# A change to a kernel

A Trainium2 kernel in raw Bass. Each change is traced through the code before it is run; then its result is given, and at the end why.

## The inputs

From the reference program:

~~~python
D_MODEL = 1024
BATCH = 1
SEQ = 256
DEPTH = 1
CHUNK = 64
DN_HEADS = 8
DN_HEAD_DIM = 64
DN_WIDTH = DN_HEADS * DN_HEAD_DIM
CONV_WIDTH = 4
POOL_GROUPS = 4
POOL_WINDOWS = (2, 4, 8, 16)
POOL_WIDTH = D_MODEL // 2
POOL_GROUP_DIM = POOL_WIDTH // POOL_GROUPS
N_BRANCH = 2
IN_WIDTH = 3 * DN_WIDTH + DN_WIDTH + 2 * DN_HEADS + POOL_WIDTH + N_BRANCH * D_MODEL
N_EXPERTS = 32
TOP_K = 4
D_FF = D_MODEL
SWIGLU_LIMIT = 7.0
SWIGLU_ALPHA = 1.702
NORM_EPS = 1e-6
kernel_name = "hybrid_deltanet_pool_moe_block"
_drawn_inputs = setup_inputs
def setup_inputs(seed: int = 0) -> dict:
    key = jax.random.key(seed)
    ks = jax.random.split(key, 24)
    f32 = jnp.float32
    nrm = lambda k, shape, s: jax.random.normal(k, shape, f32) * s
    dt = jnp.exp(jax.random.uniform(ks[4], (DEPTH, DN_HEADS), f32,
                                    math.log(1e-3), math.log(1e-1)))
    return {
        "x": jax.random.normal(ks[0], (BATCH, SEQ, D_MODEL), f32),
        "g_mix": 1.0 + nrm(ks[1], (DEPTH, D_MODEL), 0.02),
        "w_in": nrm(ks[2], (DEPTH, D_MODEL, IN_WIDTH), D_MODEL ** -0.5),
        "conv_w": nrm(ks[3], (DEPTH, CONV_WIDTH, 3 * DN_WIDTH), CONV_WIDTH ** -0.5),
        "a_log": jnp.log(jax.random.uniform(ks[5], (DEPTH, DN_HEADS), f32, 1.0, 16.0)),
        "dt_bias": dt + jnp.log(-jnp.expm1(-dt)),
        "dn_norm": 1.0 + nrm(ks[6], (DEPTH, DN_HEAD_DIM), 0.02),
        "w_up_a": nrm(ks[7], (DEPTH, DN_WIDTH, D_MODEL), DN_WIDTH ** -0.5),
        "pool_w": nrm(ks[8], (DEPTH, POOL_GROUPS, POOL_GROUP_DIM, POOL_GROUP_DIM), POOL_GROUP_DIM ** -0.5),
        "pool_scale": 1.0 + nrm(ks[9], (DEPTH, POOL_WIDTH), 0.02),
        "w_up_b": nrm(ks[10], (DEPTH, POOL_WIDTH, D_MODEL), POOL_WIDTH ** -0.5),
        "w_out": nrm(ks[11], (DEPTH, D_MODEL, D_MODEL), D_MODEL ** -0.5),
        "g_ffn": 1.0 + nrm(ks[12], (DEPTH, D_MODEL), 0.02),
        "w_router": nrm(ks[13], (DEPTH, D_MODEL, N_EXPERTS), D_MODEL ** -0.5),
        "b_router": nrm(ks[14], (DEPTH, N_EXPERTS), 0.01),
        "w_gate_up": nrm(ks[15], (DEPTH, N_EXPERTS, D_MODEL, 2 * D_FF), D_MODEL ** -0.5),
        "b_gate_up": nrm(ks[16], (DEPTH, N_EXPERTS, 2 * D_FF), 0.01),
        "w_down": nrm(ks[17], (DEPTH, N_EXPERTS, D_FF, D_MODEL), D_FF ** -0.5),
        "b_down": nrm(ks[18], (DEPTH, N_EXPERTS, D_MODEL), 0.01),
        "g_final": 1.0 + nrm(ks[19], (D_MODEL,), 0.02),
    }
def setup_inputs(seed=0):
    import zlib
    import numpy as np
    out = dict(_drawn_inputs(seed))
    spreads = {}
    factors = {'dn_norm': 2.827,
     'b_gate_up': 8.0,
     'b_down': 24.017,
     'g_final': 23.0,
     'pool_scale': 3.717,
     'b_router': 3.071}
    for name, (base, spread) in spreads.items():
        noise = np.random.default_rng([zlib.crc32(name.encode()), seed]).standard_normal(out[name].shape)
        drawn = base * np.exp(spread * noise) if base else spread * noise
        out[name] = __import__('jax').numpy.asarray(drawn.astype(out[name].dtype))
    for name, factor in factors.items():
        out[name] = (out[name] * factor).astype(out[name].dtype)
    return out
~~~

## The kernel

This version passes the check below. Parts that the changes do not touch are left out, as marked.

~~~python
from contextlib import ExitStack
import concourse.bass as bass
import numpy as np
from concourse import mybir
F32 = mybir.dt.float32
I32 = mybir.dt.int32
ALU = mybir.AluOpType
ACT = mybir.ActivationFunctionType
AX = mybir.AxisListType
P = 128
D = 1024
L = 256
TT = L // P
KD = D // P
HEADS, HD = 8, 64
HP = HEADS // 2
C = 64
NCH = L // C
SLOTS = HP * NCH
HALF = SLOTS // 2
DN = HEADS * HD
TAPS = 4
POOLS = (2, 4, 8, 16)
UPAD = 16
E = 32
# ... lines 26 to 28 left out
EPS = 1e-6
# ... lines 30 to 32 left out
GU_UNITS = KD
WD_UNITS = F // P // 2
LEVELS = (2, 4, 8, 16, 32)
# ... lines 36 to 42 stand in the diff
PARAMS, _at = {}, 0
for _n, _w in (("conv", 12 * TAPS), ("dn", 1), ("pscale", 4), ("alog", HEADS), ("dtb", HEADS),
# ... lines 45 to 49 left out
def const_table():
# ... lines 51 to 66 left out
    put("upper", e >= c)
    put("m1", (c % 2 == 1) & (e == c - 1))
# ... lines 69 to 74 stand in the diff
K0, Q0, V0, Z0, BA0, U0, GA0 = DN, 0, 2 * DN, 3 * DN, 4 * DN, 4 * DN + 16, 4 * DN + 16 + D // 2
GB0 = GA0 + D
# ... lines 77 to 85 stand in the diff
    n = WUSE.index((kind, i))
    dve = kind in W_ON_DVE
    return n, sum((k in W_ON_DVE) == dve for k, _ in WUSE[:n + 1])
JOBS = ([(n, h) for n in ("KT", "VT", "KK", "KQ", "AT") for h in (0, 1)]
# ... lines 90 to 93 left out
        + [(n, h) for n in ("WT", "U") for h in (0, 1)]
        + [("O", 0), ("DS", 0), ("WS", 1), ("O", 1), ("DS", 1), ("WS", 2), ("O", 2), ("DS", 2),
# ... lines 96 to 112 stand in the diff
    jobs(("KQ", 0), ("KQ", 1), ("AT", 0), ("AT", 1))
    filler(2)
# ... lines 115 to 123 left out
    for n in range(NCH):
# ... lines 125 to 128 left out
        if n < NCH - 1:
            jobs(("DS", n))
            filler()
# ... lines 132 to 139 stand in the diff
def on_act(job):
    return job[0][0:2] in ("KT", "VT", "AT", "TN", "NT", "WT", "U", "O")
def act_number(job):
    return sum(on_act(j) for j in JOBS[:JOB[job] + 1])
def build_program(nc, x, consts, params, w_in, pool_w, w_up_a, w_up_b, w_out, w_router,
                  w_gate_up, b_gate_up, w_down, b_down, g_final, out):
    with ExitStack() as ctx:
        def sb(name, shape, dt=F32):
            return ctx.enter_context(nc.sbuf_tensor(name, shape, dt))
        def sem(name):
            return ctx.enter_context(nc.semaphore(name))
        ps = ctx.enter_context(nc.psum_tensor("ps", [P, 8, 512], F32))
        ring = sb("ring", [P, GU_UNITS + WD_UNITS, UNIT])
        cst = sb("cst", [P, NCONST])
# ... lines 154 to 167 stand in the diff
        flag = sb("flag", [1, 2], I32)
        scr = ring[:, 0:GU_UNITS, :].rearrange("p u n -> p (u n)")
# ... lines 170 to 173 left out
        kT, qT, vT = cq[:, 0:4], cq[:, 4:8], cq[:, 8:12]
        o += 12 * L
        def slots(at):
            return scr[:, at:at + SLOTS * C].rearrange("p (s n) -> p s n", s=SLOTS)
        Kb, kd, vtok, F1, F2, A, qkT, egr = (slots(o + i * SLOTS * C) for i in range(8))
# ... lines 179 to 186 stand in the diff
        sg = zT[:, 0:2, :]
        zsig = F1.rearrange("p s n -> p (s n)").rearrange("p (b n) -> p b n", b=HP)
# ... lines 189 to 191 left out
        oT = kT
        S, Sg, vnew = state[:, 0], state[:, 1], state[:, 2]
        upa = ring[:, GU_UNITS:GU_UNITS + 2, :].rearrange("p u n -> p (u n)").rearrange(
            "p (k n) -> p k n", k=4)
# ... lines 196 to 202 stand in the diff
        selw = mo[:, 5888:6144].rearrange("p (t n) -> p t n", t=TT)
        sel = mo[:, 6144:6272].rearrange("p (t n) -> p t n", t=TT)
# ... lines 205 to 208 left out
        rt = mo[:, 7168:8192]
        h2T = hT
# ... lines 211 to 215 left out
        def cc(name):
            a, w = CONSTS[name]
            return cst[:, a:a + w]
        def pp(name):
# ... lines 220 to 225 stand in the diff
        av, ab, sp_, gtok, beta_t = (sm[:, 16 + 16 * i:32 + 16 * i].rearrange("p (t h) -> p t h", t=TT)
# ... lines 227 to 229 left out
        x_landed = [sem(f"x_landed{t}") for t in range(TT)]
        tables_landed = sem("tables_landed")
        small_landed = sem("small_landed")
        w_landed = [sem(f"w_landed{s}") for s in range(W_SLOTS)]
        upa_landed, upb_landed, wout_landed = sem("upa_landed"), sem("upb_landed"), sem("wout_landed")
# ... lines 235 to 237 left out
        ss_ready, var_sqrt, rstd_ready = sem("ss_ready"), sem("var_sqrt"), sem("rstd_ready")
        xn_ready, xT_done, hT_ready = sem("xn_ready"), sem("xT_done"), sem("hT_ready")
        w_done, w_act, w_dve = sem("w_done"), sem("w_act"), sem("w_dve")
        conv_ready, sig_ready, silu_ready = sem("conv_ready"), sem("sig_ready"), sem("silu_ready")
        sq_ready, sumsq_done, norm_sqrt, normed = (sem("sq_ready"), sem("sumsq_done"),
                                                   sem("norm_sqrt"), sem("normed"))
# ... lines 244 to 246 left out
        rows_done, rows_exp, rows_diff, f_exp, f_ready = (sem("rows_done"), sem("rows_exp"),
                                                          sem("rows_diff"), sem("f_exp"), sem("f_ready"))
        dn_pe, dn_dve, dn_act = sem("dn_pe"), sem("dn_dve"), sem("dn_act")
# ... lines 250 to 256 stand in the diff
            sem("soft_in"), sem("soft_exp"), sem("mask_ready"), sem("count_done"), sem("route_ready"))
# ... lines 258 to 261 left out
        gu_landed = [sem(f"gu_landed{u}") for u in range(GU_UNITS)]
# ... lines 263 to 278 left out
        def flat_banks(first, n):
            return ps[:, first:first + 2, :].rearrange("p b m -> p (b m)").rearrange(
                "p (s n) -> p s n", n=n)
# ... lines 282 to 287 left out
        def chunk(a, n):
            return a.rearrange("p (hp n) c -> p hp n c", hp=HP)[:, :, n, :]
# ... lines 290 to 321 stand in the diff
            def load_unit_wd(e, u):
# ... lines 323 to 325 left out
                        "a (k p) n -> p (a k) n", p=P)).then_inc(wd_landed[u], 16)
# ... lines 327 to 335 stand in the diff
            sp.wait_ge(w_done, wuse("ua", 3)[0] + 1)
            for u in range(WD_UNITS):
                load_unit_wd(0, u)
            def load_expert(i, e):
                sp.wait_ge(bias_used, i)
                load_bias(e)
                for k in range(GU_UNITS):
                    sp.wait_ge(gu_used, GU_UNITS * (i - 1) + k + 1)
# ... lines 344 to 361 left out
        def _(pe):
            def bank_free(kind, i):
                n = wuse(kind, i)[0]
                if n >= 2:
                    k2, i2 = WUSE[n - 2]
                    pe.wait_ge(w_dve if k2 in W_ON_DVE else w_act, wuse(k2, i2)[1])
                return n % 2
            def project(g, b):
                bank = bank_free("in", g)
                if b == 0:
# ... lines 372 to 378 stand in the diff
            def job(name, h):
# ... lines 380 to 384 left out
                if name in ("WS", "O", "DS"):
# ... lines 386 to 397 left out
                    for hp in range(HP):
                        for q in range(2):
                            r = slice(q * C, (q + 1) * C)
                            o_ = banks[q][:, hp * C:(hp + 1) * C]
# ... lines 402 to 405 left out
                            else:
                                if n:
                                    pe.matmul(o_, S[r, hp], chunk(egr, n)[r, hp], start=True, stop=False)
                                mm = pe.matmul(o_, vn[r, hp], chunk(qkT, n)[r, hp], start=n == 0, stop=True)
# ... lines 410 to 419 stand in the diff
                    pe.wait_ge(cols_ready, 1)
                if name == "KQ":
                    pe.wait_ge(normed, 2 * HP)
                if name == "AT":
                    after_job(pe, ("KK", h))
                if name[0] == "M":
                    pe.wait_ge(base_ready, 2 * (h + 1))
                    pe.wait_ge(lt_ready, 2 * LEVELS.index(int(level)) + h + 1)
# ... lines 428 to 436 left out
                for s in range(HALF):
                    sl = h * HALF + s
                    hp, n = sl // NCH, sl % NCH
# ... lines 440 to 464 left out
                project(g, 1)
# ... lines 466 to 476 stand in the diff
                for k in range(KD):
# ... lines 478 to 484 left out
            for t in range(TT):
                for r in range(2):
                    n = 2 * t + r
                    for q in range(2):
                        for i, (m, v) in enumerate(((tri, gtok), (ident, beta_t), (ones_blk, gtok))):
                            o_ = ps[q * C:(q + 1) * C, 6, 64 + 16 * i:80 + 16 * i].rearrange(
# ... lines 491 to 494 left out
            mm.then_inc(cols_done, 1)
# ... lines 496 to 501 stand in the diff
                    for q in range(2):
# ... lines 503 to 515 left out
            for what, *which in ORDER:
# ... lines 517 to 520 left out
                elif what == "pool":
# ... lines 522 to 527 left out
                    mm.then_inc(w_done, 1)
                elif what == "ub":
                    if which[0] == 0:
                        pe.wait_ge(upb_landed, 16)
                        pe.wait_ge(w_act, wuse("pool", 1)[1])
# ... lines 533 to 550 stand in the diff
                    pe.wait_ge(mix_ready, k // 2 + 1)
# ... lines 552 to 577 stand in the diff
                mm = pe.transpose(ps[0:E, 6, 128 + t * P:128 + (t + 1) * P], comb[:, t, 0:E], ident)
# ... lines 579 to 660 left out
        def _(dve):
            steps = [0]
            def step(ins):
                steps[0] += 1
                ins.then_inc(dve_step, 1)
                dve.wait_ge(dve_step, steps[0])
            def add_scaled(o_, a, s, b, o0=ALU.mult, o1=ALU.add):
# ... lines 668 to 682 stand in the diff
                    dve.wait_ge(xT_done, 2 * t + h + 1)
                    dve.tensor_tensor(
                        hT[:, 4 * h:4 * h + 4, t * P:(t + 1) * P],
                        ps[:, 2 + 2 * t + h, :].rearrange("p (k n) -> p k n", k=4),
                        bc(pp("gmix")[:, 4 * h:4 * h + 4], P), ALU.mult).then_inc(hT_ready, 1)
            conv = pp("conv").rearrange("p (b j) -> p b j", b=12)
            def convolve(g):
                dve.wait_ge(w_act, g + 1)
                if g == 0:
                    dve.wait_ge(pads_zeroed, 1)
                for b in (2 * g, 2 * g + 1):
                    step(dve.tensor_scalar(cq[:, b], cpad[:, b, 1:1 + L], conv[:, b, 0:1], None, ALU.mult))
                    for j in range(1, TAPS):
                        ins = add_scaled(cq[:, b], cpad[:, b, 1 + j:1 + j + L], conv[:, b, j:j + 1], cq[:, b])
                        if j < TAPS - 1:
                            step(ins)
                    ins.then_inc(conv_ready, 1)
            def silu(g):
# ... lines 701 to 712 stand in the diff
            step(dve.tensor_tensor(av, bav[:, :, HEADS:], rep(pp("dtb"), TT), ALU.add))
            add_scaled(ab, av, -1.0, av, ALU.mult, ALU.max).then_inc(ba_read, 1)
# ... lines 715 to 719 left out
            add_scaled(gtok, sp_, -1.0, rep(ea, TT), ALU.mult, ALU.mult).then_inc(g_ready, 1)
            dve.wait_ge(g_ready, 1)
            for t in range(TT):
                ins = dve.tensor_tensor(gtri[:, t], rep(tri, HEADS), bc(gtok[:, t], P), ALU.mult)
# ... lines 724 to 726 left out
            dve.tensor_copy(sm[:, 112:160], ps[:, 6, 64:112]).then_inc(cols_ready, 1)
# ... lines 728 to 730 left out
            convolve(3)
# ... lines 732 to 739 stand in the diff
                                   bc(colG, C), ALU.subtract))
            dve.tensor_scalar(F2, diff, 0.0, None, ALU.min).then_inc(rows_diff, 1)
            dve.tensor_scalar(F1, diff, 0.0, None, ALU.max).then_inc(rows_diff, 1)
# ... lines 743 to 752 stand in the diff
                kind = name.rstrip("0123456789")
                dve.wait_ge(dn_pe, JOB[(name, h)] + 1)
                if kind == "WT" and h == 0:
                    dve.wait_ge(lt_ready, 2 * len(LEVELS))
# ... lines 757 to 762 left out
                elif kind in ("WS", "DS"):
                    for q in range(2):
                        r = slice(q * C, (q + 1) * C)
                        v = banks[q][:, 0:HP * C].rearrange("p (s n) -> p s n", n=C)
                        if kind == "WS":
                            ins = dve.tensor_tensor(vnew[r], chunk(U, h)[r], v, ALU.subtract)
                        elif h == 0:
                            ins = dve.tensor_copy(S[r], v)
                        else:
                            ins = dve.tensor_tensor(S[r], Sg[r], v, ALU.add)
                    if kind == "DS":
                        ins.then_inc(s_ready, 1)
                        dve.wait_ge(s_ready, h + 1)
                        ins = dve.tensor_tensor(Sg, S, bc(egl.rearrange("p (hp n) -> p hp n", hp=HP)[
                            :, :, h + 1], C), ALU.mult)
                else:
                    for q in range(2):
# ... lines 780 to 784 left out
                        else:
                            ins = dve.tensor_tensor((A if kind == "KK" else qkT)[r, sl], v,
                                                    (F1 if kind == "KK" else F2)[r, sl], ALU.mult)
                ins.then_inc(dn_dve, 1)
            def gated(kind, i):
# ... lines 790 to 799 stand in the diff
            dve.wait_ge(f_ready, 2)
# ... lines 801 to 825 stand in the diff
                v = xs[:, t, c * 512:(c + 1) * 512]
# ... lines 827 to 846 stand in the diff
            top = rt[:, 192:208].rearrange("p (t e) -> p t e", t=TT)
            soft = rt[:, 224:288].rearrange("p (t e) -> p t e", t=TT)
            den = rt[:, 288:290]
            where = rt[:, 320:384].rearrange("p (t e) -> p t e", t=TT)
            dve.memset(rt[:, 480:488], MARK)
            dve.memset(pos[:, :, NPOS - 1:NPOS], -1.0)
            dve.memset(comb[:, :, NPOS - 1:NPOS], 0.0)
# ... lines 854 to 861 stand in the diff
                step(dve.tensor_copy(top[:, t, TOP_K:8], rt[:, 484:488]))
                step(dve.match_replace(out=left[:, t], in_to_replace=top[:, t], in_values=logit[:, t],
                                       imm_value=GONE))
                ins = dve.tensor_tensor(mask[:, t], logit[:, t, 0:E], left[:, t, 0:E], ALU.is_gt)
# ... lines 866 to 871 left out
            for t in range(TT):
# ... lines 873 to 883 stand in the diff
                    ins = dve.tensor_scalar(sel[:, t], cc("iota")[:, 0:CAP], pos[:, t, bass.ds(i, 1)], None,
# ... lines 885 to 891 left out
            def empty_gather(i):
                dve.wait_ge(turned, i + 1)
                for c in range(2):
                    ins = dve.tensor_tensor(
# ... lines 896 to 926 left out
            for t in range(TT):
# ... lines 928 to 930 left out
                dve.tensor_tensor_reduce(out=junk, in0=xs[:, t], in1=xs[:, t], scale=1.0, scalar=0.0,
                                         op0=ALU.mult, op1=ALU.add,
                                         accum_out=ssx[:, t:t + 1]).then_inc(ssf_ready, 1)
                dve.wait_ge(f_sqrt, t + 1)
                dve.reciprocal(rstd[:, t:t + 1], rstd[:, t:t + 1]).then_inc(rstd_ready, 1)
                dve.wait_ge(rstd_ready, t + 1)
                add_scaled(xn2[:, t], xs[:, t], rstd[:, t:t + 1], gfin, ALU.mult, ALU.mult).then_inc(fin_ready, 1)
        @block.scalar
        def _(act):
            fn = act.activation
# ... lines 941 to 948 stand in the diff
                    w_act, 1)
            def sigmoid(g):
                act.wait_ge(conv_ready, 2 * g + 2)
                act.wait_ge(silu_ready, g)
                fn(sg, cq[:, 2 * g:2 * g + 2], ACT.Sigmoid).then_inc(sig_ready, 1)
            def square(i):
# ... lines 955 to 964 stand in the diff
            fn(ab, ab, ACT.Exp, scale=-1.0).then_inc(act_step, 1)
            fn(ea, pp("alog"), ACT.Exp)
            act.wait_ge(act_step, 1)
            fn(ab, ab, ACT.Ln, bias=1.0).then_inc(sp_exp, 1)
# ... lines 969 to 978 left out
            fn(egl, colL, ACT.Exp).then_inc(cols_exp, 1)
# ... lines 980 to 986 stand in the diff
            fn(egr, flat_banks(4, C), ACT.Exp).then_inc(rows_exp, 1)
            fn(F2, F2, ACT.Exp).then_inc(f_exp, 1)
            act.wait_ge(rows_diff, 2)
            fn(F1, F1, ACT.Exp, scale=-1.0).then_inc(f_exp, 1)
# ... lines 991 to 994 left out
            for what, *which in ORDER:
                if what == "job" and on_act(tuple(which)):
                    name, h = which
                    act.wait_ge(dn_pe, JOB[(name, h)] + 1)
                    kind = name.rstrip("0123456789")
# ... lines 1000 to 1009 left out
                elif what == "in" and which[1] == 1:
                    g = which[0]
                    kind = GROUPS[g][0]
                    n = wuse("in", g)[0]
                    act.wait_ge(w_done, n + 1)
                    v = ps[:, n % 2, :].rearrange("p (b n) -> p b n", b=2)
                    at = 2 * sum(k == kind for k, _ in GROUPS[:g])
                    if kind == "u":
                        ins = copy(ub[:, 0, at:at + 2, UPAD:], v)
                    elif kind == "z":
                        copy(zT[:, at:at + 2], v)
# ... lines 1021 to 1028 stand in the diff
                    i = which[0]
                    n = wuse("pool", i)[0]
                    act.wait_ge(w_done, n + 1)
                    if i == 0:
                        act.wait_ge(pooled_ready, 4)
                    for b in range(2):
                        g = 2 * i + b
                        ins = fn(ub[:, 1, g, UPAD:], ps[:, n % 2, b * L:(b + 1) * L], ACT.Copy,
                                 scale=pp("pscale")[:, g:g + 1])
                    ins.then_inc(w_act, 1)
# ... lines 1039 to 1051 stand in the diff
            act.wait_ge(combT_done, 1)
            copy(combT, ps[0:E, 6, 128:128 + L]).then_inc(combT_ready, 1)
# ... lines 1054 to 1057 left out
            def expert(i):
                act.wait_ge(gmin_ready, i + 1)
                fn(sig, gmin, ACT.Sigmoid, scale=ALPHA).then_inc(gate_sig, 1)
# ... lines 1061 to 1080 left out
        def _(pool):
            steps = [0]
            def step(ins):
                steps[0] += 1
                ins.then_inc(pool_step, 1)
                pool.wait_ge(pool_step, steps[0])
# ... lines 1087 to 1106 left out
            for h in range(2):
                for src, jobname, m, o_ in ((A, "KK", "m1", T), (AT, "AT", "m1t", TTm)):
                    after_job(pool, (jobname, h))
                    step(tt(hslots(o_, h), hslots(src, h), rep(cc(m), HALF), ALU.mult))
                    tt(hslots(o_, h), rep(eye, HALF), hslots(o_, h), ALU.subtract).then_inc(base_ready, 1)
            for n, b in enumerate(LEVELS):
                for h in range(2):
# ... lines 1114 to 1120 stand in the diff
                u, s2, W = ub[:, 0], ub[:, 1], UPAD + L
# ... lines 1122 to 1125 left out
                inv = cc("inv").rearrange("p (g n) -> p g n", g=4)
# ... lines 1127 to 1164 left out
~~~

## The check

Each version is built for the chip and then run in the instruction-level simulator with its race detector on. The run must end, and the outputs must be finite and agree with the reference within bounds. A version can fail by a data race, a semaphore race, a deadlock, NaN or inf, wrong values, a read of memory that it has not written, or a refusal by the build. The simulator fills memory that was never written with NaN and refuses most reads of bytes that still belong to an earlier tile.

## Change 1, to the kernel above

~~~diff
--- before.py
+++ after.py
@@ -36,7 +36,8 @@
 CONSTS, _at = {}, 0
 for _n, _w in (("ident", P), ("tri", P), ("ones_blk", P), ("ones", P), ("before", P), ("iota", P),
                ("eye", C), ("lower", C), ("upper", C), ("m1", C), ("m1t", C),
-               ("lt2", C), ("lt4", C), ("lt8", C), ("lt16", C), ("lt32", C), ("inv", 4 * UPAD)):
+               ("lt2", C), ("lt4", C), ("lt8", C), ("lt16", C), ("lt32", C), ("inv", 4 * UPAD),
+               ("head_sum", HP * HEADS), ("head_row", HP * P)):
     CONSTS[_n] = (_at, _w)
     _at += _w
 NCONST = _at
@@ -69,6 +70,10 @@
     put("m1t", (e % 2 == 1) & (c == e - 1))
     for b in LEVELS:
         put(f"lt{b}", ((e // b) % 2 == 1) & (c // b == e // b - 1))
+    for hp in range(HP):
+        a, at = CONSTS["head_sum"][0] + hp * HEADS, CONSTS["head_row"][0] + hp * P
+        t[:, a:a + HEADS] = np.arange(HEADS)[None, :] == 2 * hp + r
+        t[:, at:at + P] = p == 2 * hp + j // C
     tok = np.arange(UPAD)
     put("inv", np.concatenate([1.0 / np.minimum(tok + 1, w) for w in POOLS])[None, :])
     return t
@@ -77,9 +82,9 @@
 GROUPS = ([("k", K0), ("k", K0 + 256), ("q", Q0), ("q", Q0 + 256), ("v", V0), ("v", V0 + 256),
            ("u", U0), ("u", U0 + 256)] + [("gb", GB0 + 256 * i) for i in range(4)]
           + [("z", Z0), ("z", Z0 + 256)] + [("ga", GA0 + 256 * i) for i in range(4)])
-W_SLOTS = 2
-WUSE = ([("in", g) for g in range(14)] + [("pool", 0), ("pool", 1)] + [("ub", i) for i in range(4)]
-        + [("in", g) for g in range(14, 18)] + [("ua", i) for i in range(4)]
+W_SLOTS = 4
+WUSE = ([("in", g) for g in range(len(GROUPS))] + [("pool", 0), ("pool", 1)]
+        + [("ub", i) for i in range(4)] + [("ua", i) for i in range(4)]
         + [("wo", i) for i in range(4)])
 W_ON_DVE = ("ub", "ua", "wo")
 def wuse(kind, i):
@@ -96,17 +101,18 @@
            ("WS", 3), ("O", 3)])
 JOB = {j: n for n, j in enumerate(JOBS)}
 def schedule():
-    blocks = iter([("in", g, b) for g in range(6, 14) for b in range(2)]
-                  + [("pool", i, 1) for i in range(2)] + [("ub", i, 1) for i in range(4)]
-                  + [("in", g, b) for g in range(14, 18) for b in range(2)])
+    blocks = iter([("in", g, b) for g in range(6, len(GROUPS)) for b in range(2)]
+                  + [("pool", i, 1) for i in range(2)] + [("ub", i, 1) for i in range(4)])
     order = []
     def jobs(*names):
         order.extend(("job",) + n for n in names)
     def filler(count=1):
         order.extend(b for b in [next(blocks, None) for _ in range(count)] if b)
+    filler()
+    order.append(("qsum",))
     filler(2)
-    order.append(("qsum",))
-    filler(4)
+    order.append(("qspread",))
+    filler(2)
     for name in ("KT", "VT", "KK"):
         jobs((name, 0), (name, 1))
         filler()
@@ -132,8 +138,8 @@
     order.append(("osquare",))
     filler()
     order.append(("osum",))
-    filler(2)
-    order.append(("onorm",))
+    filler()
+    order.append(("ospread",))
     filler(30)
     return order
 ORDER = schedule()
@@ -154,14 +160,12 @@
         par = sb("par", [P, NPARAM])
         xs = sb("xs", [P, TT, D])
         hT = sb("hT", [P, KD, L])
-        wring = sb("wring", [P, W_SLOTS, KD, 256])
+        wring = sb("wring", [P, 2, KD, 256])
         wout = sb("wout", [P, KD, D])
         gates = sb("gates", [P, 2, KD, L])
         zT = sb("zT", [P, HP, L])
         ub = sb("ub", [P, 2, 4, UPAD + L])
         TTm = sb("TTm", [P, SLOTS, C])
-        w_ba = sb("w_ba", [P, KD, 2 * HEADS])
-        poolw = sb("poolw", [P, 4, P])
         wrt = sb("wrt", [P, KD, E])
         state = sb("state", [P, 3, HP, C])
         sm = sb("sm", [P, 512])
@@ -179,8 +183,11 @@
         o += 8 * SLOTS * C
         LT = [slots(o), slots(0)]
         AT, N = slots(SLOTS * C), slots(2 * SLOTS * C)
-        T = gates[:, 0, 0:4].rearrange("p b n -> p (b n)").rearrange("p (s n) -> p s n", s=SLOTS)
-        ktok = gates[:, 0, 4:8].rearrange("p b n -> p (b n)").rearrange("p (s n) -> p s n", s=SLOTS)
+        T, ktok = (wout[:, i].rearrange("p (s n) -> p s n", s=SLOTS) for i in range(2))
+        wslot = [wring[:, 0], wring[:, 1]] + [
+            wout[:, i:i + 2].rearrange("p a n -> p (a n)").rearrange("p (k n) -> p k n", k=KD) for i in (2, 4)]
+        poolw = wout[:, 6, 0:4 * P].rearrange("p (g n) -> p g n", g=4)
+        w_ba = wout[:, 6, 4 * P:5 * P].rearrange("p (k n) -> p k n", k=KD)
         WT, U = A, AT
         xn = cq.rearrange("p b n -> p (b n)")[:, 0:TT * D].rearrange("p (t n) -> p t n", t=TT)
         sq = TTm.rearrange("p s n -> p (s n)").rearrange("p (b n) -> p b n", b=HP)
@@ -196,7 +203,8 @@
         upb = ring[:, GU_UNITS + 2:GU_UNITS + 4, :].rearrange("p u n -> p (u n)").rearrange(
             "p (k n) -> p k n", k=4)
         mo = wout.rearrange("p k n -> p (k n)")
-        xn2 = mo[:, 0:2048].rearrange("p (t n) -> p t n", t=TT)
+        zx = ub.rearrange("p a b n -> p (a b n)")
+        xn2 = zx[:, 0:2048].rearrange("p (t n) -> p t n", t=TT)
         xe = mo[:, 2048:2560].rearrange("p (k n) -> p k n", k=KD)
         gmin, sig, act_t, act_a, actT, outS = (mo[:, 2560 + 512 * i:3072 + 512 * i] for i in range(6))
         ctS = mo[:, 5632:5888]
@@ -220,6 +228,8 @@
             a, w = PARAMS[name]
             return par[:, a:a + w]
         ident, ones, ones_blk, tri, eye = cc("ident"), cc("ones"), cc("ones_blk"), cc("tri"), cc("eye")
+        head_sum, head_row = cc("head_sum"), cc("head_row")
+        inv_rows = sm[0:HEADS, 256:512]
         ssx, rstd = sm[:, 0:2], sm[:, 2:4]
         ones_c = sm[:, 4:5]
         eps_c = sm[:, 5:6]
@@ -250,7 +260,7 @@
         tok_scaled, base_ready, lt_ready = sem("tok_scaled"), sem("base_ready"), sem("lt_ready")
         qg_ready, s_ready = sem("qg_ready"), sem("s_ready")
         z_ready, pooled_ready, pool_step = sem("z_ready"), sem("pooled_ready"), sem("pool_step")
-        o_sq, o_sumsq, o_sqrt, o_ready = sem("o_sq"), sem("o_sumsq"), sem("o_sqrt"), sem("o_ready")
+        inv_ready, norms_spread, o_ready = sem("inv_ready"), sem("norms_spread"), sem("o_ready")
         mix_ready, x1_ready, xn2_ready = sem("mix_ready"), sem("x1_ready"), sem("xn2_ready")
         x2T_done, h2T_ready, logits_done = sem("x2T_done"), sem("h2T_ready"), sem("logits_done")
         soft_in, soft_exp, mask_ready, count_done, route_ready = (
@@ -290,32 +300,28 @@
         block = ctx.enter_context(nc.Block())
         @block.sync
         def _(sp):
+            for t in range(TT):
+                sp.dma_start(xs[:, t], x[t * P:(t + 1) * P, :]).then_inc(x_landed[t], 16)
             sp.dma_start(cst[:], consts).then_inc(tables_landed, 16)
             sp.dma_start(par[:], params).then_inc(tables_landed, 16)
-            for t in range(TT):
-                sp.dma_start(xs[:, t], x[t * P:(t + 1) * P, :]).then_inc(x_landed[t], 16)
             w_rows = w_in.rearrange("(k p) n -> p k n", p=P)
             def load_group(g):
                 if g >= W_SLOTS:
                     sp.wait_ge(w_done, wuse("in", g - W_SLOTS)[0] + 1)
                 col = GROUPS[g][1]
-                sp.dma_start(wring[:, g % W_SLOTS], w_rows[:, :, col:col + 256]).then_inc(
+                sp.dma_start(wslot[g % W_SLOTS], w_rows[:, :, col:col + 256]).then_inc(
                     w_landed[g % W_SLOTS], 16)
             load_group(0)
-            sp.dma_start(w_ba[:], w_rows[:, :, BA0:BA0 + 2 * HEADS]).then_inc(small_landed, 16)
+            sp.dma_start(w_ba, w_rows[:, :, BA0:BA0 + 2 * HEADS]).then_inc(small_landed, 16)
             load_group(1)
-            sp.dma_start(poolw[:], pool_w.rearrange("g c d -> c g d")).then_inc(small_landed, 16)
+            sp.dma_start(poolw, pool_w.rearrange("g c d -> c g d")).then_inc(small_landed, 16)
             sp.dma_start(wrt[:], w_router.rearrange("(k p) e -> p k e", p=P)).then_inc(small_landed, 16)
             for g in range(2, len(GROUPS)):
                 load_group(g)
-                if g == 6:
+                if g == 7:
                     sp.dma_start(upb, w_up_b.rearrange("(k p) n -> p k n", p=P)).then_inc(upb_landed, 16)
-                if g == 8:
+                if g == 9:
                     sp.dma_start(upa, w_up_a.rearrange("(k p) n -> p k n", p=P)).then_inc(upa_landed, 16)
-                if g in (9, 10):
-                    a = (g - 9) * 4
-                    sp.dma_start(wout[:, a:a + 4], w_out.rearrange("(k p) n -> p k n", p=P)[
-                        :, a:a + 4, :]).then_inc(wout_landed, 16)
             def load_unit_gu(e, k):
                 sp.dma_start(ring[:, k, :], w_gate_up[bass.ds(e, 1), k * P:(k + 1) * P, :].rearrange(
                     "a p n -> p (a n)")).then_inc(gu_landed[k], 16)
@@ -327,9 +333,14 @@
             def load_bias(e):
                 sp.dma_start(b_gu, b_gate_up[bass.ds(e, 1), :]).then_inc(bias_landed, 16)
             sp.wait_ge(o_ready, HP)
-            for k in range(GU_UNITS):
+            for k in range(4):
                 load_unit_gu(0, k)
-            sp.wait_ge(w_done, wuse("in", len(GROUPS) - 1)[0] + 1)
+            sp.wait_ge(w_done, wuse("pool", 1)[0] + 1)
+            for a in (0, 4):
+                sp.dma_start(wout[:, a:a + 4], w_out.rearrange("(k p) n -> p k n", p=P)[
+                    :, a:a + 4, :]).then_inc(wout_landed, 16)
+            for k in range(4, GU_UNITS):
+                load_unit_gu(0, k)
             load_bias(0)
             sp.dma_start(b_dn, b_down).then_inc(late_landed, 16)
             sp.dma_start(gfin, g_final.to_broadcast([P, D])).then_inc(late_landed, 16)
@@ -372,7 +383,7 @@
                     pe.wait_ge(w_landed[g % W_SLOTS], 16 * (g // W_SLOTS + 1))
                 for k in range(KD):
                     mm = pe.matmul(ps[:, bank, b * L:(b + 1) * L],
-                                   wring[:, g % W_SLOTS, k, b * P:(b + 1) * P], hT[:, k, :],
+                                   wslot[g % W_SLOTS][:, k, b * P:(b + 1) * P], hT[:, k, :],
                                    start=k == 0, stop=k == KD - 1)
                 if b == 1:
                     mm.then_inc(w_done, 1)
@@ -410,10 +421,9 @@
                     mm.then_inc(dn_pe, 1)
                     return
                 if (name, h) == ("KT", 0):
-                    pe.wait_ge(normed, HP)
+                    pe.wait_ge(normed, 2 * HP)
                     pe.wait_ge(rows_diff, 1)
                     pe.wait_ge(rows_exp, 1)
-                    pe.wait_ge(norm_sqrt, 2)
                 if name == "VT":
                     pe.wait_ge(silu_ready, 6)
                 if (name, h) == ("VT", 0):
@@ -466,11 +476,17 @@
             def sums_of_squares(i):
                 pe.wait_ge(sq_ready, i + 1)
                 if i:
-                    pe.wait_ge(norm_sqrt, 1)
+                    pe.wait_ge(normed, HP * i)
                 for hp in range(HP):
-                    mm = pe.matmul(ps[:, 2 + hp // 2, (hp % 2) * L:(hp % 2 + 1) * L], ones_blk,
-                                   sq[:, hp], start=True, stop=True)
+                    mm = pe.matmul(ps[0:HEADS, 7, 0:L], head_sum[:, hp * HEADS:(hp + 1) * HEADS],
+                                   sq[:, hp], start=hp == 0, stop=hp == HP - 1)
                 mm.then_inc(sumsq_done, 1)
+            def spread_norms(i):
+                pe.wait_ge(inv_ready, i + 1)
+                for hp in range(HP):
+                    mm = pe.matmul(ps[:, (2, 2, 6)[i] + hp // 2, (hp % 2) * L:(hp % 2 + 1) * L],
+                                   head_row[0:HEADS, hp * P:(hp + 1) * P], inv_rows, start=True, stop=True)
+                mm.then_inc(norms_spread, 1)
             group(0)
             pe.wait_ge(small_landed, 48)
             for t in range(TT):
@@ -496,6 +512,7 @@
             group(3)
             sums_of_squares(0)
             group(4)
+            spread_norms(0)
             pe.wait_ge(g_ready, 2)
             for hp in range(HP):
                 for t in range(TT):
@@ -533,18 +550,18 @@
                     up_project("ub", which[0], upb, ub[:, 1, :, UPAD:])
                 elif what == "qsum":
                     sums_of_squares(1)
+                elif what == "qspread":
+                    spread_norms(1)
+                elif what == "ospread":
+                    spread_norms(2)
                 elif what == "osum":
-                    pe.wait_ge(o_sq, 1)
-                    for hp in range(HP):
-                        mm = pe.matmul(ps[:, 2 + hp // 2, (hp % 2) * L:(hp % 2 + 1) * L], ones_blk,
-                                       sq[:, hp], start=True, stop=True)
-                    mm.then_inc(o_sumsq, 1)
+                    sums_of_squares(2)
             pe.wait_ge(upa_landed, 16)
             pe.wait_ge(o_ready, HP)
             for i in range(4):
                 up_project("ua", i, upa, zT)
             pe.wait_ge(wout_landed, 32)
-            for i in range(4):
+            def mix_out(i):
                 t, c = i // 2, i % 2
                 bank = bank_free("wo", i)
                 for k in range(KD):
@@ -552,26 +569,34 @@
                     mm = pe.matmul(ps[:, bank, :], gates[:, 0, k, t * P:(t + 1) * P],
                                    wout[:, k, c * 512:(c + 1) * 512], start=k == 0, stop=k == KD - 1)
                 mm.then_inc(w_done, 1)
-            for t in range(TT):
+            def turn(t):
                 pe.wait_ge(xn2_ready, t + 1)
                 for k in range(KD):
                     mm = pe.transpose(ps[:, 2 + 2 * t + k // 4, (k % 4) * P:(k % 4 + 1) * P],
                                       xn2[:, t, k * P:(k + 1) * P], ident)
                     if k % 4 == 3:
                         mm.then_inc(x2T_done, 1)
-            for t in range(TT):
+            def route(t):
                 pe.wait_ge(h2T_ready, 2 * t + 2)
                 for k in range(KD):
-                    mm = pe.matmul(ps[:, 6, t * E:(t + 1) * E], h2T[:, k, t * P:(t + 1) * P], wrt[:, k],
+                    mm = pe.matmul(ps[:, 6 + t, 0:E], h2T[:, k, t * P:(t + 1) * P], wrt[:, k],
                                    start=k == 0, stop=k == KD - 1)
                 mm.then_inc(logits_done, 1)
+            mix_out(0)
+            mix_out(1)
+            mix_out(2)
+            turn(0)
+            mix_out(3)
+            route(0)
+            turn(1)
+            route(1)
             mask = rt[:, 64:64 + TT * E].rearrange("p (t e) -> p t e", t=TT)
             pe.wait_ge(mask_ready, 1)
-            pe.matmul(ps[:, 7, 0:E], cc("before"), mask[:, 0], start=True, stop=True)
-            pe.matmul(ps[:, 7, E:2 * E], ones, mask[:, 0], start=True, stop=False)
-            pe.matmul(ps[:, 7, E:2 * E], cc("before"), mask[:, 1], start=False, stop=True)
-            pe.matmul(ps[0:1, 7, 64:64 + E], ones[:, 0:1], mask[:, 0], start=True, stop=False)
-            pe.matmul(ps[0:1, 7, 64:64 + E], ones[:, 0:1], mask[:, 1], start=False, stop=True).then_inc(
+            pe.matmul(ps[:, 2, 0:E], cc("before"), mask[:, 0], start=True, stop=True)
+            pe.matmul(ps[:, 2, E:2 * E], ones, mask[:, 0], start=True, stop=False)
+            pe.matmul(ps[:, 2, E:2 * E], cc("before"), mask[:, 1], start=False, stop=True)
+            pe.matmul(ps[0:1, 2, 64:64 + E], ones[:, 0:1], mask[:, 0], start=True, stop=False)
+            pe.matmul(ps[0:1, 2, 64:64 + E], ones[:, 0:1], mask[:, 1], start=False, stop=True).then_inc(
                 count_done, 1)
             pe.wait_ge(flag_ready, 1)
             for t in range(TT):
@@ -668,15 +693,20 @@
                 return dve.scalar_tensor_tensor(out=o_, in0=a, scalar=s, in1=b, op0=o0, op1=o1)
             dve.memset(eps_c, EPS).then_inc(zero_ready, 1)
             junk = zT.rearrange("p b n -> p (b n)")
-            for t in range(TT):
-                dve.wait_ge(x_landed[t], 16)
+            def mean_square(t):
                 step(dve.tensor_tensor_reduce(out=junk, in0=xs[:, t], in1=xs[:, t], scale=1.0, scalar=0.0,
                                               op0=ALU.mult, op1=ALU.add, accum_out=ssx[:, t:t + 1]))
-            dve.tensor_scalar(ssx, ssx, 1.0 / D, EPS, ALU.mult, ALU.add).then_inc(ss_ready, 1)
-            dve.wait_ge(var_sqrt, 1)
-            step(dve.reciprocal(rstd, rstd))
-            for t in range(TT):
-                dve.tensor_scalar(xn[:, t], xs[:, t], rstd[:, t:t + 1], None, ALU.mult).then_inc(xn_ready, 1)
+                dve.tensor_scalar(ssx[:, t:t + 1], ssx[:, t:t + 1], 1.0 / D, EPS, ALU.mult, ALU.add).then_inc(
+                    ss_ready, 1)
+            def scale_rows(n, t, o_, ready):
+                dve.wait_ge(var_sqrt, n + 1)
+                step(dve.reciprocal(rstd[:, t:t + 1], rstd[:, t:t + 1]))
+                dve.tensor_scalar(o_[:, t], xs[:, t], rstd[:, t:t + 1], None, ALU.mult).then_inc(ready, 1)
+            for t in range(TT):
+                dve.wait_ge(x_landed[t], 16)
+                mean_square(t)
+            for t in range(TT):
+                scale_rows(t, t, xn, xn_ready)
             dve.wait_ge(tables_landed, 32)
             for t in range(TT):
                 for h in range(2):
@@ -701,12 +731,16 @@
                 dve.wait_ge(sig_ready, g + 1)
                 dve.tensor_tensor(cq[:, 2 * g:2 * g + 2], cq[:, 2 * g:2 * g + 2], sg, ALU.mult).then_inc(
                     silu_ready, 1)
+            def invert_norms(i):
+                dve.wait_ge(norm_sqrt, i + 1)
+                dve.reciprocal(inv_rows, inv_rows).then_inc(inv_ready, 1)
+            def spread(i, hp):
+                return ps[:, (2, 2, 6)[i] + hp // 2, (hp % 2) * L:(hp % 2 + 1) * L]
             def normalise(i):
-                dve.wait_ge(norm_sqrt, i + 1)
-                step(dve.reciprocal(sq, sq))
+                dve.wait_ge(norms_spread, i + 1)
                 for hp in range(HP):
                     v = (kT, qT)[i][:, hp]
-                    add_scaled(v, v, (1.0, HD ** -0.5)[i], sq[:, hp], ALU.mult, ALU.mult).then_inc(normed, 1)
+                    add_scaled(v, v, (1.0, HD ** -0.5)[i], spread(i, hp), ALU.mult, ALU.mult).then_inc(normed, 1)
             convolve(0)
             dve.wait_ge(ba_done, 1)
             bav = ps[:, 6, 0:32].rearrange("p (t n) -> p t n", t=TT)
@@ -732,8 +766,9 @@
             silu(3)
             dve.wait_ge(cols_exp, 1)
             dve.tensor_tensor(bEG, colB, eG, ALU.mult).then_inc(cols_all, 1)
+            invert_norms(0)
+            convolve(4)
             normalise(0)
-            convolve(4)
             dve.wait_ge(rows_done, 1)
             diff = Kb
             step(dve.tensor_tensor(diff, flat_banks(4, C),
@@ -743,10 +778,6 @@
             silu(4)
             convolve(5)
             silu(5)
-            normalise(1)
-            dve.wait_ge(rows_exp, 1)
-            dve.wait_ge(normed, 2 * HP)
-            dve.tensor_tensor(egr, egr, qT.rearrange("p b (n c) -> p (b n) c", c=C), ALU.mult).then_inc(qg_ready, 1)
             dest = {"KT": ktok, "VT": vtok, "AT": AT, "TN": T, "NT": TTm, "WT": WT, "U": U}
             def empty(name, h):
                 banks = bank_q((name, h))
@@ -790,10 +821,8 @@
                 n, count = wuse(kind, i)
                 dve.wait_ge(w_done, n + 1)
                 side = 1 if kind == "ub" else 0
-                if i == 0 and kind == "ub":
-                    dve.wait_ge(w_act, wuse("in", 11)[1])
-                if i == 0 and kind == "ua":
-                    dve.wait_ge(w_act, wuse("in", 17)[1])
+                if i == 0:
+                    dve.wait_ge(w_act, wuse("in", len(GROUPS) - 1)[1])
                 v = gates[:, side, 2 * i:2 * i + 2]
                 dve.tensor_tensor(v, v, ps[:, n % 2, :].rearrange("p (b n) -> p b n", b=2),
                                   ALU.mult).then_inc(w_dve, 1)
@@ -801,25 +830,33 @@
             for what, *which in ORDER:
                 if what == "job":
                     empty(*which)
-                elif what == "ub" and which[0]:
+                elif what == "ub":
                     gated("ub", which[0])
-                elif (what, *which) == ("ub", 0, 1):
+                elif (what, *which) == ("in", 14, 1):
                     dve.wait_ge(w_act, wuse("in", 13)[1])
                     dve.tensor_tensor(zT[:], zT[:], zsig, ALU.mult).then_inc(z_ready, 1)
-                    gated("ub", 0)
-                elif what == "onorm":
-                    dve.wait_ge(o_sqrt, 1)
-                    step(dve.reciprocal(sq, sq))
+                elif what == "qsum":
+                    invert_norms(1)
+                elif what == "qspread":
+                    normalise(1)
+                    dve.wait_ge(rows_exp, 1)
+                    dve.wait_ge(normed, 2 * HP)
+                    dve.tensor_tensor(egr, egr, qT.rearrange("p b (n c) -> p (b n) c", c=C),
+                                      ALU.mult).then_inc(qg_ready, 1)
+                elif what == "osum":
+                    invert_norms(2)
+                elif what == "ospread":
+                    dve.wait_ge(norms_spread, 3)
                     dve.wait_ge(z_ready, 1)
                     for hp in range(HP):
-                        step(add_scaled(zT[:, hp], zT[:, hp], pp("dn"), sq[:, hp], ALU.mult, ALU.mult))
+                        step(add_scaled(zT[:, hp], zT[:, hp], pp("dn"), spread(2, hp), ALU.mult, ALU.mult))
                         dve.tensor_tensor(zT[:, hp], oT[:, hp], zT[:, hp], ALU.mult).then_inc(o_ready, 1)
             for i in range(4):
                 gated("ua", i)
                 dve.wait_ge(w_dve, wuse("ua", i)[1])
                 dve.tensor_tensor(gates[:, 0, 2 * i:2 * i + 2], gates[:, 0, 2 * i:2 * i + 2],
                                   gates[:, 1, 2 * i:2 * i + 2], ALU.add).then_inc(mix_ready, 1)
-            for i in range(4):
+            def add_mixer(i):
                 t, c = i // 2, i % 2
                 n, count = wuse("wo", i)
                 dve.wait_ge(w_done, n + 1)
@@ -827,20 +864,22 @@
                 dve.tensor_tensor(v, v, ps[:, n % 2, :], ALU.add).then_inc(w_dve, 1)
                 if c == 1:
                     dve.wait_ge(w_dve, count)
-                    step(dve.tensor_tensor_reduce(out=junk, in0=xs[:, t], in1=xs[:, t], scale=1.0, scalar=0.0,
-                                                  op0=ALU.mult, op1=ALU.add, accum_out=ssx[:, t:t + 1]))
-            dve.tensor_scalar(ssx, ssx, 1.0 / D, EPS, ALU.mult, ALU.add).then_inc(ss_ready, 1)
-            dve.wait_ge(var_sqrt, 2)
-            step(dve.reciprocal(rstd, rstd))
-            for t in range(TT):
-                dve.tensor_scalar(xn2[:, t], xs[:, t], rstd[:, t:t + 1], None, ALU.mult).then_inc(xn2_ready, 1)
-            for t in range(TT):
+                    mean_square(t)
+            def empty_turned(t):
                 for h in range(2):
                     dve.wait_ge(x2T_done, 2 * t + h + 1)
                     dve.tensor_tensor(
                         h2T[:, 4 * h:4 * h + 4, t * P:(t + 1) * P],
                         ps[:, 2 + 2 * t + h, :].rearrange("p (k n) -> p k n", k=4),
                         bc(pp("gffn")[:, 4 * h:4 * h + 4], P), ALU.mult).then_inc(h2T_ready, 1)
+            add_mixer(0)
+            add_mixer(1)
+            scale_rows(2, 0, xn2, xn2_ready)
+            add_mixer(2)
+            empty_turned(0)
+            add_mixer(3)
+            scale_rows(3, 1, xn2, xn2_ready)
+            empty_turned(1)
             logit = rt[:, 512:512 + TT * (E + 4)].rearrange("p (t e) -> p t e", t=TT)
             mask = rt[:, 64:128].rearrange("p (t e) -> p t e", t=TT)
             left = rt[:, 640:640 + TT * (E + 4)].rearrange("p (t e) -> p t e", t=TT)
@@ -854,8 +893,8 @@
             dve.memset(outS, 0.0).then_inc(out_copied, 1)
             dve.memset(ctS, 0.0).then_inc(zero_ready, 1)
             for t in range(TT):
-                dve.wait_ge(logits_done, TT)
-                step(dve.tensor_tensor(logit[:, t, 0:E], ps[:, 6, t * E:(t + 1) * E], pp("brouter"), ALU.add))
+                dve.wait_ge(logits_done, t + 1)
+                step(dve.tensor_tensor(logit[:, t, 0:E], ps[:, 6 + t, 0:E], pp("brouter"), ALU.add))
                 step(dve.tensor_copy(logit[:, t, E:E + 4], rt[:, 480:484]))
                 step(dve.max(out=top[:, t], in_=logit[:, t, 0:E]))
                 dve.tensor_scalar(soft[:, t], logit[:, t, 0:E], top[:, t, 0:1], None, ALU.subtract).then_inc(soft_in, 1)
@@ -873,11 +912,11 @@
                 step(dve.tensor_scalar(comb[:, t, 0:ROUNDS * E].rearrange("p (r e) -> p r e", r=ROUNDS),
                                        rep(soft[:, t], ROUNDS), den[:, t:t + 1], None, ALU.mult))
             dve.wait_ge(count_done, 1)
-            step(add_scaled(where, ps[:, 7, 0:TT * E].rearrange("p (t e) -> p t e", t=TT), 1.0, mask,
+            step(add_scaled(where, ps[:, 2, 0:TT * E].rearrange("p (t e) -> p t e", t=TT), 1.0, mask,
                             ALU.add, ALU.mult))
             for r in range(ROUNDS):
                 step(dve.tensor_scalar(pos[:, :, r * E:(r + 1) * E], where, -1.0 - r * CAP, None, ALU.add))
-            step(dve.tensor_reduce(rt[0:1, 490:491], ps[0:1, 7, 64:64 + E], AX.X, ALU.max))
+            step(dve.tensor_reduce(rt[0:1, 490:491], ps[0:1, 2, 64:64 + E], AX.X, ALU.max))
             dve.tensor_copy(flag[0:1, 0:1], rt[0:1, 490:491]).then_inc(flag_ready, 1)
             def build_sel(i):
                 for t in range(TT):
@@ -941,8 +980,11 @@
             def copy(o_, i_):
                 return act.copy(o_, i_)
             act.wait_ge(zero_ready, 1)
-            act.wait_ge(ss_ready, 1)
-            fn(rstd, ssx, ACT.Sqrt).then_inc(var_sqrt, 1)
+            def root(n, t):
+                act.wait_ge(ss_ready, n + 1)
+                fn(rstd[:, t:t + 1], ssx[:, t:t + 1], ACT.Sqrt).then_inc(var_sqrt, 1)
+            root(0, 0)
+            root(1, 1)
             def to_conv(g):
                 act.wait_ge(w_done, g + 1)
                 copy(cpad[:, 2 * g:2 * g + 2, 4:], ps[:, g % 2, :].rearrange("p (b n) -> p b n", b=2)).then_inc(
@@ -955,10 +997,9 @@
                 act.wait_ge(silu_ready, 2 * i + 2)
                 act.wait_ge(normed, HP * i)
                 fn(sq, (kT, qT)[i], ACT.Square).then_inc(sq_ready, 1)
-            def norm_root(done, count, ready, scale=1.0):
-                act.wait_ge(done, count)
-                fn(sq, flat_banks(2, L), ACT.Sqrt, bias=eps_c,
-                   scale=scale).then_inc(ready, 1)
+            def norm_root(i, scale=1.0):
+                act.wait_ge(sumsq_done, i + 1)
+                fn(inv_rows, ps[0:HEADS, 7, 0:L], ACT.Sqrt, bias=eps_c[0:HEADS], scale=scale).then_inc(norm_sqrt, 1)
             to_conv(0)
             act.wait_ge(ba_read, 1)
             act.wait_ge(tables_landed, 32)
@@ -980,7 +1021,7 @@
             sigmoid(2)
             to_conv(3)
             sigmoid(3)
-            norm_root(sumsq_done, 1, norm_sqrt)
+            norm_root(0)
             square(1)
             to_conv(4)
             act.wait_ge(rows_diff, 1)
@@ -1021,8 +1062,6 @@
                         after_job(act, ("KK", 1))
                         ins = fn(zsig[:, at:at + 2], v, ACT.Sigmoid)
                     else:
-                        if kind == "ga" and at == 0:
-                            act.wait_ge(dn_pe, JOB[("M32", 1)] + 1)
                         ins = fn(gates[:, 1 if kind == "gb" else 0, at:at + 2], v, ACT.Sigmoid)
                     ins.then_inc(w_act, 1)
                 elif what == "pool":
@@ -1039,13 +1078,13 @@
                 elif what == "osquare":
                     act.wait_ge(dn_dve, len(JOBS))
                     act.wait_ge(dn_act, act_number(("O", NCH - 1)))
-                    fn(sq, oT, ACT.Square).then_inc(o_sq, 1)
+                    fn(sq, oT, ACT.Square).then_inc(sq_ready, 1)
                 elif what == "qsum":
-                    norm_root(sumsq_done, 2, norm_sqrt)
+                    norm_root(1)
                 elif what == "osum":
-                    norm_root(o_sumsq, 1, o_sqrt, 1.0 / HD)
-            act.wait_ge(ss_ready, 2)
-            fn(rstd, ssx, ACT.Sqrt).then_inc(var_sqrt, 1)
+                    norm_root(2, 1.0 / HD)
+            root(2, 0)
+            root(3, 1)
             soft = rt[:, 224:288].rearrange("p (t e) -> p t e", t=TT)
             act.wait_ge(soft_in, TT)
             fn(soft, soft, ACT.Exp).then_inc(soft_exp, 1)
@@ -1114,7 +1153,7 @@
                     if n >= 2:
                         pool.wait_ge(dn_pe, JOB[(f"M{LEVELS[n - 2]}", h)] + 1)
                     tt(hslots(LT[n % 2], h), hslots(AT, h), rep(cc(f"lt{b}"), HALF), ALU.mult).then_inc(lt_ready, 1)
-                if n != 1:
+                if n != len(LEVELS) - 1:
                     continue
                 pool.wait_ge(w_act, wuse("in", 7)[1])
                 after_job(pool, ("KQ", 1))
~~~

### Trace

1. The diff, in order.
- CONSTS and const_table gain head_sum (32 columns) and head_row (512 columns).
- W_SLOTS goes from 2 to 4. WUSE puts all 18 "in" groups first, then pool, ub, ua, wo.
- schedule() interleaves filler, qsum and qspread; ospread replaces onorm.
- wring stays at 2 physical slots. T, ktok, wslot 2 and 3, poolw and w_ba move into wout. xn2 moves to ub. inv_rows is sm[0:8, 256:512].
- Semaphores inv_ready and norms_spread are new; o_sq, o_sumsq and o_sqrt go.
- SP: x loads first, and wout loads after o_ready and w_done of pool 1.
- PE: head sums go to ps[0:8, 7, 0:256], spread_norms goes to banks 2,3 or 6,7, mixer, transposes and router interleave, and counts go to bank 2.
- DVE: mean_square, scale_rows, invert_norms and spread are new. The prologue becomes invert_norms(0), convolve(4), normalise(0). The ORDER branches and the tail change too.
- ACT: root(n, t) and norm_root(i) change; the wait before "ga" gates goes. Pool: its filter changes from level 1 to the last level.

2. Space. cst grows by 544 × 4 = 2176 B per partition. w_ba (512 B) and poolw (2048 B) go, 2560 B in all. The sum shrinks by 384 B, and wring keeps its size.

3. Weight ring. For g = 0..3, load_group fills wslot[0..3] with no wait. For g = 4 it waits `w_done >= wuse("in", 0)[0] + 1` = 1. For g = 17 it waits 14 and fills slot 1. PE waits 16·(g//4+1): 16 for g = 0, 32 for g = 4, 80 for g = 17. Slots 2 and 3 are wout[:, 2:4] and [:, 4:6]; T and ktok are [:, 0] and [:, 1]; poolw and w_ba are in [:, 6]. These do not overlap. Can w_out overwrite any too early? SP first waits `o_ready, HP` (all jobs done) and then `w_done` of ("pool", 1), which is PE's last reader of poolw and comes after every "in" group. No conflict.

4. Head sums. lhsT head_sum[:, 8 columns] has K = 128 and M = 8, and rhs sq[:, hp] has N = 256. start is set at hp = 0 only, so four matmuls accumulate in bank 7, rows 0..7. The Sqrt with bias eps_c[0:HEADS] covers the same 8 partitions. The spread uses K = 8. The shapes agree. Definitions of r, p and j in const_table are left out.

5. Spread banks. spread_norms(1) rewrites banks 2,3, which normalise(0) reads. It waits `inv_ready, 2`, and DVE issues invert_norms(1) after normalise(0); sums_of_squares(1) also waits `normed, HP * i` = 4. That pair is ordered. spread_norms(2) writes bank 7 after inv_ready 3, which follows ACT's read of bank 7.

6. The k-norm prologue across three queues. Each engine's waits block its own stream, so the order of calls matters. The hunks print both sides.
- ACT: `sigmoid(2)`, `to_conv(3)`, `sigmoid(3)`, `norm_root(0)`, `square(1)`, `to_conv(4)`.
- DVE: `silu(3)`, the bEG product, `invert_norms(0)`, `convolve(4)`, `normalise(0)`.
- PE: group(3), sums_of_squares(0), group(4), spread_norms(0).

7. Values here. PE's group(4) needs w_act 3 for its bank, from to_conv(2): met. sums_of_squares(0) waits sq_ready 1 and no normed value. norm_root(0) waits sumsq_done 1, then norm_sqrt becomes 1. DVE's invert_norms(0) passes and inv_ready becomes 1. PE's spread_norms(0) can run, and norms_spread becomes 1.

8. DVE next enters convolve(4). Its first line is `dve.wait_ge(w_act, g + 1)`, so w_act must reach 5. Who has incremented w_act? Only to_conv(0..3) so far, which gives 4. The fifth is to_conv(4); later increments come after it in ACT's stream. Some ACT prologue lines are left out, but the numbering wuse("in", g)[1] = g + 1 leaves one increment per group.

9. ACT stands before to_conv(4), in square(1). Its waits are `act.wait_ge(silu_ready, 2 * i + 2)` = 4, met by silu(3), and `act.wait_ge(normed, HP * i)` = 4. normed is incremented only by `.then_inc(normed, 1)` in normalise, four times for i = 0. The value is 0, because DVE has not reached normalise(0).

10. Could another path release either one? normalise(0) sits behind convolve(4) in DVE's stream. to_conv(4) sits behind square(1) in ACT's stream. In the old order normalise(0) preceded convolve(4), so normed reached 4 first. Now DVE waits for w_act 5 from ACT, and ACT waits for normed 4 from DVE. Neither increment depends on timing, so the cycle closes on every schedule. PE stops soon too: group(5) can take bank 1 once w_act is 4, but the bank for group(6) needs w_act 5.

11. The tail, briefly. ss_ready counts 1, 2, then 3, 4; root(2, 0) waits 3 and root(3, 1) waits 4. mix_out(2) waits the w_dve count of wo 0, which add_mixer(0) gives. turn(0) waits xn2_ready 1, given after add_mixer(1). mix_out(3) follows turn(0) and needs add_mixer(1). empty_turned(0) precedes add_mixer(3). No cycle there. xn2 in ub[0:2048] is written after ub's last projection reader.

12. Router banks. Logits go to bank 6 for t = 0 and bank 7 for t = 1, so PE's route(1) does not meet DVE's read of bank 6. The counts in bank 2 follow mask_ready, after empty_turned has read it.

13. Weighing. The unseen sm layout around columns 256:512 and the const_table variables stay open, but would matter only later. The wait cycle between convolve(4) and square(1) is certain and lies in the prologue, before any output. The forecast is a deadlock: DVE at w_act >= 5, ACT at normed >= 4.

Verdict before the run: it deadlocks (chance of passing: 2 in 100).

### Result

The version deadlocked.

~~~text
DeadlockException: Deadlock detected!
simulate(): machine quiescent with 27 timeline(s) still parked — deadlock:
  core 0 I-2365: parked on SemWait { wait: SyncWait { sync_type: semaphore, id: 121, ant_name: Some("w_act"), wait_mode: sem_ge_imm, wait_value: Some(5), wait_reg: None }, receive_overhead_ns: 7 }
  core 0 I-2874: parked on SemWait { wait: SyncWait { sync_type: semaphore, id: 129, ant_name: Some("normed"), wait_mode: sem_ge_imm, wait_value: Some(4), wait_reg: None }, receive_overhead_ns: 8 }
[cut]
~~~

## Trying a fix

Steps 8 to 10 of the trace already found this fault. The message's `w_act` wait for 5 is DVE's in convolve(4), and its `normed` wait for 4 is ACT's in square(1). The message is cut after these two of 27 timelines. The repair issues to_conv(4) ahead of square(1), which keeps the new DVE order.

~~~diff
--- before.py
+++ after.py
@@ -1023,6 +1023,6 @@
             sigmoid(3)
             norm_root(0)
+            to_conv(4)
             square(1)
-            to_conv(4)
             act.wait_ge(rows_diff, 1)
             fn(egr, flat_banks(4, C), ACT.Exp).then_inc(rows_exp, 1)
~~~

`to_conv(4)` needs only `w_done` 5 from group(4), which PE issues before spread_norms(0). It raises `w_act` to 5, so convolve(4) and normalise(0) run, `normed` reaches 4 and square(1) follows. No count changes, and `sq` is still overwritten only after PE has read it. The remaining risk is a second fault behind the first: the left-out `sm` layout under `inv_rows`, the variables of const_table, or the rearranged tail. None shows in printed code. Chance of passing: 85 in 100.

The patched version passed the check.

The run confirms that issuing `to_conv(4)` first ends the deadlock; the patched version was not run on a chip. The patch cures the fault and keeps DVE's new order. It leaves `square(1)` waiting for `normed` 4, so `square(1)` still starts only after `normalise(0)`. In the printed code of change 1, `normalise` no longer reads `sq`: PE's sums do, and `norm_root(0)`, ahead of `square(1)` on ACT's stream, already waits for them. The cause gives DVE the `w_act` wait, but the message names no engine: PE's `bank_free` for group 6 waits for the same value.

## Why change 1 failed

The deciding rule comes from the code: a stream cannot pass an unmet `wait_ge`, and the calls behind it cannot give their increments. The kernel before the change had the same ACT wait but ran `normalise(0)` before `convolve(4)`, which protected it. The Trainium skill's page on debugging hangs lists an unsatisfiable set of semaphore waits as a cause of hangs, so a chip would hang too (not run).

The trace in hindsight. Steps 6 to 10 decided it, and they hold. Recounted: 2176 B added against 2560 B removed, 384 B saved; group 17 waits for `w_done` 14 and PE for 80. Step 8 leaned on left-out ACT lines but backed the count with `wuse("in", g)[1]` = g + 1. The open doubts of step 13, the `sm` columns from 256 to 512 and the `const_table` variables, are not settled by the deadlock; the patched version keeps both and passes the simulator's check. Step 13 is wrong that these doubts would matter only later: `norm_root(0)` writes `inv_rows`, and `sums_of_squares(0)` reads `head_sum`, ahead of the cycle. The trace named no second fault, and the run of the patched version showed none.

To carry over. When a call is moved ahead of another on one engine's stream, take each of its waits, find the engine call that gives that count, and check that neither that call nor anything ahead of it on its stream waits, directly or through another engine, for the call just delayed. When an intermediate buffer's consumer changes, recheck whether its old reuse wait still names the true last reader.
